# A change to a kernel

A Trainium2 kernel in raw Bass. Each change is traced through the code before it is run; then its result is given, and at the end why.

## The inputs

From the reference program:

~~~python
D_MODEL = 1024
BATCH = 1
SEQ = 1024
DEPTH = 2
N_META = 16
BLOCK_Q = 128
PAD = BLOCK_Q - N_META
HG_WIDTH = D_MODEL // 2
HG_HEADS = 4
HG_DK = HG_WIDTH // HG_HEADS
HG_DV = HG_WIDTH // HG_HEADS
HG_CHUNK = 64
DA_WIDTH = D_MODEL // 4
DA_HEADS = 4
DA_DV = DA_WIDTH // DA_HEADS
DA_DQK = DA_DV // 2
FX_WIDTH = D_MODEL // 4
FX_HEADS = 4
FX_DH = FX_WIDTH // FX_HEADS
MIX_WIDTH = HG_WIDTH + DA_WIDTH + FX_WIDTH
IN_SIZES = (HG_WIDTH, HG_WIDTH, HG_WIDTH, HG_WIDTH,
            DA_WIDTH, DA_WIDTH, DA_WIDTH,
            FX_WIDTH, FX_WIDTH, FX_WIDTH, FX_HEADS)
IN_WIDTH = sum(IN_SIZES)
N_GROUPS = 4
EXPERTS_PER_GROUP = 8
N_EXPERTS = N_GROUPS * EXPERTS_PER_GROUP
TOP_K = 2
D_EXPERT = D_MODEL // 2
MOE_BLOCK = 128
ROPE_THETA = 10000.0
EPS = 1e-6
NEG = -1e30
TINY = 1e-30
kernel_name = "hymba_hgrn2_diff_fox_hmoe"
_drawn_inputs = setup_inputs
def setup_inputs(seed: int = 0) -> dict:
    key = jax.random.key(seed)
    ks = jax.random.split(key, 20)
    nrm = jax.random.normal
    f32 = jnp.float32
    return {
        "x": nrm(ks[0], (BATCH, SEQ, D_MODEL), f32),
        "meta_tokens": nrm(ks[1], (N_META, D_MODEL), f32),
        "norm_mix": 1.0 + 0.02 * nrm(ks[2], (DEPTH, D_MODEL), f32),
        "w_in": nrm(ks[3], (DEPTH, D_MODEL, IN_WIDTH), f32) * D_MODEL ** -0.5,
        "hgrn_lb": 0.5 * nrm(ks[4], (DEPTH, HG_WIDTH), f32),
        "hgrn_norm": 1.0 + 0.02 * nrm(ks[5], (DEPTH, HG_DV), f32),
        "diff_lambda": 0.1 * nrm(ks[6], (DEPTH, 4, DA_DQK), f32),
        "diff_norm": 1.0 + 0.02 * nrm(ks[7], (DEPTH, DA_DV), f32),
        "fox_bias": 3.0 + 0.1 * nrm(ks[8], (DEPTH, FX_HEADS), f32),
        "fox_norm": 1.0 + 0.02 * nrm(ks[9], (DEPTH, FX_DH), f32),
        "w_out": nrm(ks[10], (DEPTH, MIX_WIDTH, D_MODEL), f32) * MIX_WIDTH ** -0.5,
        "norm_ffn": 1.0 + 0.02 * nrm(ks[11], (DEPTH, D_MODEL), f32),
        "w_group": nrm(ks[12], (DEPTH, D_MODEL, N_GROUPS), f32) * D_MODEL ** -0.5,
        "b_group": 0.01 * nrm(ks[13], (DEPTH, N_GROUPS), f32),
        "w_router": nrm(ks[14], (DEPTH, D_MODEL, N_EXPERTS), f32) * D_MODEL ** -0.5,
        "b_router": 0.01 * nrm(ks[15], (DEPTH, N_EXPERTS), f32),
        "w1": nrm(ks[16], (DEPTH, N_EXPERTS, D_MODEL, D_EXPERT), f32) * D_MODEL ** -0.5,
        "w3": nrm(ks[17], (DEPTH, N_EXPERTS, D_MODEL, D_EXPERT), f32) * D_MODEL ** -0.5,
        "w2": nrm(ks[18], (DEPTH, N_EXPERTS, D_EXPERT, D_MODEL), f32) * D_EXPERT ** -0.5,
        "norm_final": 1.0 + 0.02 * nrm(ks[19], (D_MODEL,), f32),
    }
def setup_inputs(seed=0):
    import zlib
    import numpy as np
    out = dict(_drawn_inputs(seed))
    spreads = {}
    factors = {'b_group': 3.755, 'b_router': 3.046, 'norm_final': 2.835}
    for name, (base, spread) in spreads.items():
        noise = np.random.default_rng([zlib.crc32(name.encode()), seed]).standard_normal(out[name].shape)
        drawn = base * np.exp(spread * noise) if base else spread * noise
        out[name] = __import__('jax').numpy.asarray(drawn.astype(out[name].dtype))
    for name, factor in factors.items():
        out[name] = (out[name] * factor).astype(out[name].dtype)
    return out
~~~

## The kernel

This version passes the check below. Parts that the changes do not touch are left out, as marked.

~~~python
import math
from contextlib import ExitStack
import numpy as np
import concourse.bass as bass
from concourse import mybir
F32 = mybir.dt.float32
I32 = mybir.dt.int32
F32R = mybir.dt.float32r
ALU = mybir.AluOpType
ACT = mybir.ActivationFunctionType
AX = mybir.AxisListType
D = 1024
SEQ = 1024
DEPTH = 2
META = 16
L = META + SEQ
P = 128
T = 1 + SEQ // P
KD = D // P
HEADS = 4
HW = 128
AW = 64
DQK = AW // 2
# ... lines 24 to 29 left out
EXPERTS = GROUPS * PER_GROUP
# ... lines 31 to 42 left out
LEVELS = [64, 32, 16, 8, 4, 2, 1]
NL = len(LEVELS) + 1
PHASES = 8
ONE = 1
def rows(j):
    return META if j == 0 else P
# ... lines 49 to 58 left out
def bundles(j):
    return [list(range(i, min(i + 4, j + 1))) for i in range(0, j + 1, 4)]
FIRST = [sum(len(bundles(i)) for i in range(j)) for j in range(T + 1)]
BUNDLES = FIRST[T]
ALL = 2 * HEADS
TILES = ALL * T
TURNS = ALL * BUNDLES
def maps_of(n):
    return 2 if n < HEADS else 1
UNITS = [(n, j, c) for n in range(ALL) for j in range(T) for c in range(maps_of(n))]
LAST = [max(u for u, (n, j, _) in enumerate(UNITS) if n * T + j == t) for t in range(TILES)]
def ahead(t):
    upto = [min(LAST[i] + 2, len(UNITS) - 1) for i in (t - 1, t) if i >= 0]
    return list(range((upto[0] if t else 1) + 1, upto[-1] + 1))
def first_turn(t):
    return t // T * BUNDLES + FIRST[t % T]
CUTS = [(0, 352), (352, 704), (704, L)]
PARTS = len(CUTS)
QA = [0]
QD = [0]
for n_ in range(ALL):
    QA.append(QA[-1] + (2 * PARTS if n_ < HEADS else 2 * PARTS + 1))
# ... lines 81 to 94 stand in the diff
    def begin(self, turn):
        self.turn, self.n = turn, 0
        self.last = (self.semaphore, self.base + turn * self.every)
    def made(self, instruction):
        self.n += 1
        instruction.then_inc(self.semaphore, 1)
        self.last = (self.semaphore, self.base + self.turn * self.every + self.n)
    def after(self, semaphore, value):
        self.last = (semaphore, ONE + value)
    def settle(self):
        self.engine.wait_ge(*self.last)
    def end(self):
        assert self.n == self.every, (self.semaphore, self.n, self.every)
def build(nc, A, out, stop=PHASES, depth=DEPTH):
    nc.disable_value_cache = True
    with ExitStack() as ctx:
        def sb(name, shape, dt=F32):
            return ctx.enter_context(nc.sbuf_tensor(name, shape, dt))
        from_one = []
        def signal(name):
            return ctx.enter_context(nc.semaphore(name))
        def sem(name):
            from_one.append(signal(name))
            return from_one[-1]
# ... lines 119 to 125 stand in the diff
        lb = sb("lb", [P, DEPTH, HEADS])
        rest = sb("rest", [P, DEPTH, HEADS])
        lbt = sb("lbt", [P, 3, HEADS])
        lamv = sb("lamv", [P, DEPTH, 4, DQK])
# ... lines 130 to 138 left out
        rstd = sb("rstd", [P, T])
        negmax = sb("negmax", [P, 2 * T])
        rowsum = sb("rowsum", [P, 2 * T])
        rinv = sb("rinv", [P, 2 * T])
        rneg = sb("rneg", [P, T])
# ... lines 144 to 146 left out
        pairs = sb("pairs", [1, 2], I32)
        pairs_f = sb("pairs_f", [1, 2])
        blk_expert = sb("blk_expert", [1, 2 * ROUNDS], I32)
        ARENA = 41456
# ... lines 151 to 157 stand in the diff
        uT = arena[:, 0:KD * L].rearrange("p (k n) -> p k n", k=KD)
        mix = arena[:, KD * L:KD * L + T * D].rearrange("p (j d) -> p j d", j=T)
# ... lines 160 to 162 left out
            def take(self, *shape, parts=P):
                n = int(np.prod(shape))
                assert self.at + n <= ARENA - P, (self.at + n, ARENA)
                v = arena[0:parts, self.at:self.at + n]
                self.at += n
                if len(shape) == 2:
                    v = v.rearrange("p (a b) -> p a b", a=shape[0])
                if len(shape) == 3:
                    v = v.rearrange("p (a b c) -> p a b c", a=shape[0], b=shape[1])
                return v
# ... lines 173 to 190 left out
        S = s.take(2, P)
# ... lines 192 to 197 left out
        sets = [[rounded[:, (4 * b + i) * L:(4 * b + i + 1) * L] for i in range(4)] for b in range(2)]
        def operands_of(n):
            return sets[(n + 1) % 2]
        sel_read = arena[:, SCRATCH + 4 * L:SCRATCH + 4 * L + 8 * P].rearrange("p (a n) -> p a n", a=8)
# ... lines 202 to 218 stand in the diff
        cos = s.take(L)
        sin = s.take(L)
        SK, SQ = cos, sin
# ... lines 222 to 233 stand in the diff
        uT2 = s.take(KD, L)
        mT = s.take(2, KD, P)
        s = Place(SCRATCH + D)
        w_r = s.take(KD, ROUTES)
        ones = s.take(P)
        earlier = s.take(P)
# ... lines 240 to 258 left out
        both = s.take(T, EXPERTS)
# ... lines 260 to 270 left out
        late = s.take(EXPERTS)
# ... lines 272 to 284 left out
        after = s.take(ROUNDS)
# ... lines 286 to 306 left out
        ps = ctx.enter_context(nc.psum_tensor("ps", [P, 8, 512], F32))
# ... lines 308 to 315 left out
        s_gamma, s_clean = signal("s_gamma"), signal("s_clean")
# ... lines 317 to 327 left out
        h_f, h_q, h_ig, h_igc = sem("h_f"), sem("h_q"), sem("h_ig"), sem("h_igc")
        h_gexp, h_clamped, h_logf, h_diff = sem("h_gexp"), sem("h_clamped"), sem("h_logf"), sem("h_diff")
        h_decay, h_factor, h_glast = sem("h_decay"), sem("h_factor"), sem("h_glast")
        h_lvl, h_at, h_ktT, h_ktTc = sem("h_lvl"), sem("h_at"), sem("h_ktT"), sem("h_ktTc")
        h_o, h_oc, h_ds, h_S = sem("h_o"), sem("h_oc"), sem("h_ds"), sem("h_S")
        h_eg, h_ss, h_rstd, h_out = sem("h_eg"), sem("h_ss"), sem("h_rstd"), sem("h_out")
        h_v, h_a = sem("h_v"), sem("h_a")
        t_w = [signal("t_w0"), signal("t_w1")]
        t_proj, t_raw, t_perm, t_rot = sem("t_proj"), sem("t_raw"), sem("t_perm"), sem("t_rot")
        t_parts, t_rep, t_qa, t_qd = sem("t_parts"), sem("t_rep"), sem("t_qa"), sem("t_qd")
        t_dk, t_dec = sem("t_dk"), signal("t_dec")
# ... lines 339 to 344 stand in the diff
        f_p, f_x, f_act, f_d = (sem(n) for n in ("f_p", "f_x", "f_act", "f_d"))
        p_w = signal("p_w")
        p_tp, p_ta, p_tv, p_mm, p_h = (sem(n) for n in ("p_tp", "p_ta", "p_tv", "p_mm", "p_h"))
        r_w, r_sc, r_done = signal("r_w"), signal("r_sc"), sem("r_done")
        r_turn = sem("r_turn")
        r_lg, r_v, r_exp, r_m, r_rank, r_cnt, r_dest, r_A, r_tot = (sem(n) for n in (
# ... lines 351 to 354 left out
        m_xt, m_xtc, m_h, m_e, m_v, m_g, m_gt, m_gtc, m_ya, m_yv = (sem(n) for n in (
# ... lines 356 to 363 left out
        def wait_alone(engine, semaphore, value):
            engine.wait_ge(semaphore, value)
            engine.sem_inc(passed, 1)
# ... lines 367 to 374 left out
        def _(sp):
            def load_gamma(row):
                sp.dma_start(gamma[:, :], row.partition_broadcast(P)).then_inc(s_gamma, 16)
# ... lines 378 to 392 left out
            with sp.Fori(0, depth) as layer:
                load_gamma(A["norm_mix"][layer])
                if stop > 1:
                    w = A["w_in"][layer].rearrange("(p k) c -> p k c", k=KD)
                    sp.dma_start(w_fq, w[:, :, 0:2 * HW]).then_inc(h_wfq, 16)
                    sp.dma_start(w_ig, w[:, :, 2 * HW:4 * HW]).then_inc(h_wig, 16)
                    sp.dma_start(masks, A["c_masks"]).then_inc(h_const, 16)
# ... lines 400 to 406 stand in the diff
                        w = A["w_in"][layer].rearrange("(p k) c -> p k c", k=KD)
                        sp.dma_start(w_qk[b], w[:, :, at:at + 2 * AW]).then_inc(t_w[b], 16)
                    load_qk(0)
                    load_qk(1)
                    with sp.Fori(1, HEADS) as head:
# ... lines 412 to 414 left out
                        sp.dma_start(w_fq, w[:, :, bass.ds(head * 4 * HW, 2 * HW)]).then_inc(h_wfq, 16)
                        wait_alone(sp, h_ig, ONE + t * T)
                        sp.dma_start(w_ig, w[:, :, bass.ds(head * 4 * HW + 2 * HW, 2 * HW)]).then_inc(h_wig, 16)
# ... lines 418 to 423 left out
                if stop > 2:
                    w = A["w_in"][layer].rearrange("(p k) c -> p k c", k=KD)
                    sp.dma_start(w_ff, w[:, :, BAND_FF:BAND_FF + HEADS]).then_inc(f_w, 16)
                    for dst, src in ((sel_read, "c_sel"), (swap, "c_swap"), (cos, "c_cos"), (sin, "c_sin"), (fx_c, "c_fx")):
                        sp.dma_start(dst, A[src]).then_inc(v_t, 16)
                    for n in (2, 3, 4, 5):
                        wait_alone(sp, t_proj, ONE + layer * ALL * PARTS + (n - 1) * PARTS)
                        load_qk(n)
                    wait_alone(sp, f_st, layer * 32 + 32)
                    wait_alone(sp, t_dk, ONE + layer * 3 + 2)
                    for head in range(HEADS):
# ... lines 435 to 443 stand in the diff
                    meet(sp, layer, 3)
                if stop > 5:
                    sp.dma_start(w_r, A["w_route"][layer].rearrange("(p k) c -> p k c", k=KD)).then_inc(r_w, 16)
                    sp.dma_start(b_r, A["b_route"][layer].partition_broadcast(P)).then_inc(r_w, 16)
                    for dst, src in ((earlier, "c_earlier"), (valid, "c_valid"), (first4, "c_first4"), (first8, "c_first8"),
                                     (blk_no, "c_blk_no")):
                        sp.dma_start(dst, A[src]).then_inc(r_w, 16)
# ... lines 451 to 482 left out
        def _(act):
            nc.scalar.preload_act_table_set("natural_log_exp_and_others")
            steps = [Steps(act, n_act[0], 2 * T), Steps(act, n_act[1], 2 * T), Steps(act, n_act[2], 2 * (T - 1))]
            def norm_stats(which, turn, j, count=T, first=0):
# ... lines 487 to 489 left out
                st.made(act.activation(lnss[0:r, j:j + 1], ss[0:r, j:j + 1], ACT.Ln, bias=eps[0:r, :],
                                       scale=1.0 / D))
# ... lines 492 to 494 left out
            def norm_copy(which, turn, j):
                r = rows(j)
                act.wait_ge(n_tp[which], ONE + turn * 2 * T + 2 * j + 1)
                act.activation((uT, uT2)[which][:, 0:4, cols(j)], ps[:, 2, :].rearrange("p (k n) -> p k n", k=4)[:, :, 0:r],
                               ACT.Copy).then_inc(n_ua[which], 1)
# ... lines 500 to 502 left out
            act.wait_ge(s_initd, 2)
            act.activation(lams[:, :, :], lams[:, :, :], ACT.Exp).then_inc(s_init, 1)
# ... lines 505 to 511 stand in the diff
                    act.wait_ge(t_proj, ONE + H0 + n * PARTS + x + 1)
                    act.wait_ge(t_parts, ONE + layer * HEADS * PARTS + n * PARTS + x)
                    act.activation(raw[:, 0:hi - lo], ps[:, 2, 0:hi - lo], ACT.Copy).then_inc(t_raw, 1)
                elif kind == "a":
                    done = layer * QA[ALL] + QA[n] + 2 * x
                    act.wait_ge(t_proj, ONE + H0 + n * PARTS + x + 1)
                    act.activation(ops[1][AW:2 * AW, lo:hi], ps[AW:2 * AW, 2, 0:hi - lo], ACT.Copy).then_inc(t_qa, 1)
                    act.wait_ge(t_qa, ONE + done + 1)
                    act.activation(ops[1][0:AW, lo:hi], ops[1].bitcast(F32)[AW:2 * AW, lo:hi], ACT.Copy)\
                       .then_inc(t_qa, 1)
                elif kind in "ce":
                    act.wait_ge(t_rep, ONE + layer * HEADS * 4 * PARTS + n * 4 * PARTS + 4 * x + (1 if kind == "c" else 3))
                    act.activation(ops[0 if kind == "c" else 2][:, lo:hi], ps[:, 2, 0:hi - lo], ACT.Copy)\
                       .then_inc(t_qa, 1)
# ... lines 526 to 529 left out
            def attend_act(layer):
                U0, G0, J0 = layer * len(UNITS), layer * TURNS, layer * TILES
                def exps(u):
# ... lines 533 to 540 stand in the diff
                    n, j = divmod(t, T)
                    g, tiles, r = first_turn(t) + b, bundles(j)[b], rows(j)
                    act.wait_ge(t_T, ONE + G0 + g + 1)
                    if g >= 3:
                        act.wait_ge(t_pv, ONE + G0 + g - 2)
                    wide_ = r if j == 0 else P * len(tiles)
# ... lines 547 to 583 stand in the diff
                act.activation(lnss[:, :], ss[:, :], ACT.Ln, bias=eps[:, :], scale=1.0 / width).then_inc(own, 1)
                act.wait_ge(own, ONE + turn + 1)
                act.activation(rstd[:, :], lnss[:, :], ACT.Exp, scale=-0.5).then_inc(done, 1)
# ... lines 587 to 758 left out
        def _(pe):
# ... lines 760 to 770 left out
            def project(dst, w, lo, hi):
                for a, b in chunks(L):
                    for k in range(KD):
                        mm = pe.matmul(dst[0:hi - lo, a:b], w[:, k, lo:hi], uT[:, k, a:b],
                                       start=(k == 0), stop=(k == KD - 1))
                return mm
            bank2 = []
# ... lines 778 to 796 stand in the diff
                    else:
                        bank2.append((t_qa, ONE + layer * QA[ALL] + QA[n] + 2 * x + 1))
                        bank2.append((t_qd, ONE + layer * QD[ALL] + QD[n] + x + 1))
                elif kind == "b":
                    pe.wait_ge(t_raw, ONE + layer * HEADS * PARTS + n * PARTS + x + 1)
                    pe.matmul(out, swap[:, :], raw[:, 0:hi - lo], start=True, stop=True).then_inc(t_perm, 1)
                    bank2.append((t_rot, ONE + layer * HEADS * PARTS + n * PARTS + x + 1))
                else:
                    g = "cdef".index(kind)
                    if g == 0:
                        pe.wait_ge(t_parts, ONE + layer * HEADS * PARTS + n * PARTS + x + 1)
                    pe.matmul(out, sel[:, 2 * g, :], xh[:, 0:hi - lo], start=True, stop=False)
                    pe.matmul(out, sel[:, 2 * g + 1, :], xl[:, 0:hi - lo], start=False, stop=True).then_inc(t_rep, 1)
                    if kind in "ce":
                        bank2.append((t_qa, ONE + layer * QA[ALL] + QA[n] + 2 * x + (1 if kind == "c" else 2)))
                    else:
                        bank2.append((t_qd, ONE + layer * QD[ALL] + QD[n] + 2 * x + (1 if kind == "d" else 2)))
            def attend_pe(layer):
                U0, G0, J0 = layer * len(UNITS), layer * TURNS, layer * TILES
                def scores(u):
                    n, j, c = UNITS[u]
                    r, wide_, side, ops = rows(j), META + P * j, side_of(u, j), operands_of(n)
                    if j == 0 and c == 0:
                        pe.wait_ge(t_qa, ONE + layer * QA[ALL] + QA[n + 1])
                        pe.wait_ge(t_qd, ONE + layer * QD[ALL] + QD[n + 1])
                    if n == HEADS and j == 0:
                        pe.wait_ge(t_dk, ONE + layer * 3 + 3)
                    if j == T - 1 and c == 0 and n + 1 < ALL:
                        for semaphore, value in bank2:
                            pe.wait_ge(semaphore, value)
                        bank2.clear()
                    if u >= 2:
                        pe.wait_ge(t_P, ONE + U0 + u - (0 if j == T - 1 and c == 1 else 1))
                    pairs_ = [(ops[2 * c], ops[2 * c + 1])] if n < HEADS else \
                        [(ops[0], ops[1]), (ops[0], ops[2]), (ops[3], DK)]
                    for x, y in pieces(side, wide_):
                        for i, (q, k) in enumerate(pairs_):
                            mm = pe.matmul(flat[0:r, side + x:side + y], q[:, cols(j)], k[:, x:y],
                                           start=(i == 0), stop=False, skip_group_check=True)
                        lo = max(x, cols(j).start)
                        if lo < y:
                            at = lo - cols(j).start
                            mm = pe.matmul(flat[0:r, side + lo:side + y], ident_r[:, 0:r], causal_r[:, at:at + y - lo],
                                           start=False, stop=True, skip_group_check=True)
                    mm.then_inc(t_S, 1)
                def turn_weights(t, b):
# ... lines 843 to 849 stand in the diff
                            pe.wait_ge(semaphore, ONE + value)
                    if g >= 2:
                        if j == 0:
                            wait_alone(pe, t_WT, ONE + G0 + g - 1)
                        else:
                            pe.wait_ge(t_WT, ONE + G0 + g - 1)
                    for m, i in enumerate(bundles(j)[b]):
                        mm = pe.transpose(ps[0:rows(i), 5 + g % 2, m * P:m * P + r],
                                          weights_in(n, j, 0)[0:r, cols(i)], ident[0:r, 0:r])
# ... lines 859 to 899 stand in the diff
                meet(pe, layer, 0)
# ... lines 901 to 1117 left out
        def _(pool):
# ... lines 1119 to 1161 left out
        def _(v):
# ... lines 1163 to 1214 left out
            st.settle()
            st.end()
# ... lines 1217 to 1223 stand in the diff
            def squares(st, x, sq, ready, turn):
                st.settle()
                st.made(v.tensor_tensor(sq, x, x, ALU.mult))
                st.settle()
                v.tensor_reduce(ss[:, :], sq, AX.X, ALU.add).then_inc(ready, 1)
                st.after(ready, turn + 1)
# ... lines 1230 to 1236 stand in the diff
                    v.wait_ge(t_perm, ONE + H0 + x + 1)
                    v.tensor_tensor(rot[:, 0:wide_], ps[:, 2, 0:wide_], sin[:, lo:hi], ALU.mult).then_inc(t_rot, 1)
                    st.made(v.tensor_tensor(raw[:, 0:wide_], raw[:, 0:wide_], cos[:, lo:hi], ALU.mult))
# ... lines 1240 to 1263 left out
            def attend_dve(layer):
                U0, G0, J0, st = layer * len(UNITS), layer * TURNS, layer * TILES, ats
                def peak(u):
                    n, j, c = UNITS[u]
                    r, wide_, side, at = rows(j), META + P * j, side_of(u, j), 2 * j + c
                    v.wait_ge(t_S, ONE + U0 + u + 1)
                    v.tensor_reduce(negmax[0:r, at:at + 1], flat[0:r, side:side + wide_], AX.X, ALU.max, negate=True)\
                     .then_inc(t_max, 1)
                def join(t):
                    n, j = divmod(t, T)
# ... lines 1274 to 1282 stand in the diff
                    v.scalar_tensor_tensor(out=E1[0:r, 0:wide_], in0=E2[0:r, 0:wide_], scalar=rneg[0:r, j:j + 1],
                                           in1=E1[0:r, 0:wide_], op0=ALU.mult, op1=ALU.add).then_inc(t_W, 1)
                def turned(t, b):
                    n, j = divmod(t, T)
                    g, tiles, r = first_turn(t) + b, bundles(j)[b], rows(j)
                    v.wait_ge(t_T, ONE + G0 + g + 1)
                    v.wait_ge(t_pv, ONE + G0 + g - 2)
                    wide_ = r if j == 0 else P * len(tiles)
                    v.tensor_copy(WT[0:r, g % 3, 0:wide_], ps[0:r, 5 + g % 2, 0:wide_]).then_inc(t_WT, 1)
                def mixed(n):
# ... lines 1293 to 1337 stand in the diff
                        v.tensor_scalar(SQ, SQ, 0.0, fx_c[:, 1:2], ALU.mult, ALU.add).then_inc(t_dk, 1)
                    if n == HEADS - 1 and j == 5:
# ... lines 1340 to 1345 stand in the diff
            with v.Fori(0, depth) as layer:
                v.wait_ge(s_gamma, layer * 32 + 16)
# ... lines 1348 to 1353 left out
                if stop > 1:
                    v.memset(ig[:, 0, :], 0.0).then_inc(s_clean, 1)
# ... lines 1356 to 1358 left out
                    with v.Fori(0, HEADS) as head:
# ... lines 1360 to 1383 left out
                        def halves(x, li, part):
                            n = LEVELS[li]
                            lo = 0 if n < META else META
# ... lines 1387 to 1425 left out
                        def within(j):
                            r = rows(j)
                            v.wait_ge(h_lvl, ONE + t * T + j + 1)
                            lo = 0 if j else sum(n >= META for n in LEVELS)
# ... lines 1430 to 1461 left out
                        v.tensor_tensor(mix[:, :, bass.ds(head * HW, HW)], oh, eg, ALU.mult).then_inc(h_out, 1)
# ... lines 1463 to 1465 left out
                if stop > 2:
                    wait_alone(v, v_t, layer * 80 + 80)
                    v.tensor_copy(sel, sel_read).then_inc(s_clean, 1)
# ... lines 1469 to 1476 stand in the diff
                    v.tensor_copy(ffx[:, 512:1024], ps[64:64 + HEADS, 0, :]).then_inc(f_d, 1)
                    v.tensor_copy(ffx[:, 1024:L], ps[0:HEADS, 1, 0:META]).then_inc(f_d, 1)
                    v.wait_ge(f_d, ONE + layer * 8 + 3)
                    v.tensor_scalar(ffx, ffx, fbias[:, bass.ds(layer, 1)], None, ALU.add).then_inc(f_x, 1)
# ... lines 1481 to 1500 left out
                if stop > 4:
                    def copy_mT(j):
                        v.wait_ge(p_tp, ONE + layer * 2 * T + 2 * j + 2)
                        v.wait_ge(p_mm, ONE + layer * T + max(j - 1, 0))
# ... lines 1505 to 1510 stand in the diff
                        if j + 1 < T:
                            copy_mT(j + 1)
                        v.wait_ge(p_mm, ONE + layer * T + j + 1)
                        v.tensor_tensor(h[0:r, j, :], h[0:r, j, :], bigps[j % 2][0:r, 0:D], ALU.add)\
# ... lines 1515 to 1701 left out
def constants():
# ... lines 1703 to 1720 left out
    scale = np.where(n < AW, f(DQK) ** f(-0.5), f(1)).astype(f)[:, None]
    c["c_cos"] = (np.cos(ang)[n % (DQK // 2)] * scale).astype(f)
    c["c_sin"] = (np.sin(ang)[n % (DQK // 2)] * scale).astype(f)
    sel = np.zeros((P, 8, P), f)
# ... lines 1725 to 1751 left out
def layout(inputs):
    a = {k: np.ascontiguousarray(v) for k, v in inputs.items()}
    hg, at = HEADS * HW, HEADS * AW
    q0, f0, i0, g0 = 0, hg, 2 * hg, 3 * hg
# ... lines 1756 to 1784 left out
~~~

## The check

Each version is built for the chip and then run in the instruction-level simulator with its race detector on. The run must end, and the outputs must be finite and agree with the reference within bounds. A version can fail by a data race, a semaphore race, a deadlock, NaN or inf, wrong values, a read of memory that it has not written, or a refusal by the build. The simulator fills memory that was never written with NaN and refuses most reads of bytes that still belong to an earlier tile.

## Change 1, to the kernel above

~~~diff
--- before.py
+++ after.py
@@ -81,14 +81,18 @@
     QD.append(QD[-1] + (2 * PARTS if n_ < HEADS else PARTS))
 ORDER_DA = ["a0", "b0", "a1", "c0", "d0", "e0", "f0", "b1", "a2", "c1", "d1", "e1", "f1", "b2", "c2", "d2", "e2", "f2"]
 DURING_V = {(j, s): ORDER_DA[2 * j + s] for j in range(T) for s in range(2)}
-DURING_DA = {(0, 0): "a0", (0, 2): "b0", (1, 0): "a1", (1, 1): "c0", (1, 2): "d0", (2, 0): "e0", (2, 1): "f0",
-             (2, 2): "b1", (3, 0): "a2", (3, 1): "c1", (3, 2): "d1", (4, 0): "e1", (4, 1): "f1", (4, 2): "b2",
-             (5, 0): "c2", (5, 2): "d2", (6, 0): "e2", (6, 2): "f2"}
-DURING_FX = {(0, 0): "a0", (1, 0): "a1", (2, 0): "a2"}
+PLAN_DA = {0: ["a0.0", "a0.1", "a0.2", "a0.3", "b0"], 2: ["a1.0", "a1.1", "a1.2", "a1.3", "c0"],
+           3: ["d0", "e0", "f0", "b1", None], 4: ["a2.0", "a2.1", "a2.2", "a2.3", "c1"],
+           5: ["d1", "e1", "f1", "b2", None], 6: ["c2", "d2", "e2", "f2", None]}
+PLAN_FX = {0: ["a0.0", "a0.1", "a0.2", "a0.3", None], 2: ["a1.0", "a1.1", "a1.2", "a1.3", None],
+           4: ["a2.0", "a2.1", "a2.2", "a2.3", None]}
+POINTS = 5
 def piece_at(n, j, slot):
+    if n >= 1 and j == 1:
+        return {3: "o", 4: "g"}.get(slot)
     if n + 1 >= ALL:
         return None
-    return (DURING_DA if n + 1 < HEADS else DURING_FX).get((j, slot))
+    return (PLAN_DA if n + 1 < HEADS else PLAN_FX).get(j, [None] * POINTS)[slot]
 class Steps:
     def __init__(self, engine, semaphore, every, base=0):
         self.engine, self.semaphore, self.every, self.base = engine, semaphore, every, ONE + base
@@ -119,7 +123,9 @@
         h = sb("h", [P, T, D])
         ident = sb("ident", [P, P])
         causal = sb("causal", [P, P])
-        gamma = sb("gamma", [P, D])
+        with nc.sbuf_tensor("gamma", [P, D], F32) as gamma:
+            pass
+        gamma_r = sb("gamma_r", [P, D], F32R)
         gain_hg = sb("gain_hg", [P, DEPTH, HW])
         gain_da = sb("gain_da", [P, DEPTH, AW])
         gain_fx = sb("gain_fx", [P, DEPTH, AW])
@@ -151,7 +157,7 @@
         with nc.sbuf_tensor("arena", [P, ARENA], F32) as arena:
             pass
         SCRATCH = KD * L + T * D
-        ROUNDED = 8 * L + 2 * 352 + 10 * P + 3 * L
+        ROUNDED = 9 * L + 2 * P + 3 * L
         below = sb("below", [P, SCRATCH])
         rounded = sb("rounded", [P, ROUNDED], F32R)
         above = sb("above", [P, ARENA - SCRATCH - ROUNDED])
@@ -202,17 +208,18 @@
         at = 8 * L
         wide = CUTS[0][1]
         xh, xl = rounded[:, at:at + wide], rounded[:, at + wide:at + 2 * wide]
-        sel = rounded[:, at + 2 * wide:at + 2 * wide + 8 * P].rearrange("p (a n) -> p a n", a=8)
+        rot = arena[:, SCRATCH + at + wide:SCRATCH + at + 2 * wide]
         DK = rounded[:, at:at + L]
-        at += 2 * wide + 8 * P
+        sel = gamma_r[:, :].rearrange("p (a n) -> p a n", a=8)
+        at += L
         causal_r, ident_r = (rounded[:, at + i * P:at + (i + 1) * P] for i in range(2))
         at += 2 * P
         dh, dl = (rounded[0:HEADS, at + i * L:at + (i + 1) * L] for i in (1, 2))
         assert at + 3 * L == ROUNDED
         s = Place(SCRATCH + at)
-        powers = [s.take(L) for _ in range(3)]
+        powers = [s.take(L) for _ in range(4)]
         ffx = powers[0][0:HEADS]
-        raw, rot = s.take(wide), s.take(wide)
+        raw = s.take(wide)
         V = s.take(T, 2 * HEADS * AW)
         WT = s.take(3, 512)
         fl = WT.rearrange("p a b -> p (a b)")[0:HEADS, 0:L]
@@ -222,12 +229,19 @@
         swap = s.take(P)
         w_ff = s.take(KD, HEADS)
         fx_c = s.take(1 + 1 + HEADS)
-        ah = [s.take(T, AW), s.take(T, AW)]
+        OT = s.take(4 * P + META)
+        ah = s.take(T, AW)
+        rinv_a = s.take(2, 2 * T)
         w_qk = [mix[:, 0:KD, D - 2 * P + b * P:D - P + b * P] for b in range(2)]
         def weights_in(n, j, c):
+            t = n * T + j
             if n < HEADS:
-                return powers[2] if c else powers[(n * T + j) % 2]
-            return powers[(0, 2, 1)[(n * T + j - HEADS * T) % 3]]
+                return powers[3] if c else powers[t % 3]
+            return powers[(0, 3, 1, 2)[(t - HEADS * T) % 4]]
+        def turned_out(j):
+            if j == 0:
+                return OT[0:AW, 4 * P:4 * P + META]
+            return OT[(j - 1) % 2 * AW:(j - 1) % 2 * AW + AW, (j - 1) // 2 * P:(j - 1) // 2 * P + P]
         s = Place(0)
         w_o = s.take(KD, D)
         s = Place(SCRATCH + 8 * D)
@@ -339,6 +353,7 @@
         t_S, t_max, t_P, t_W = sem("t_S"), sem("t_max"), sem("t_P"), sem("t_W")
         t_T, t_WT, t_pv, t_oc = sem("t_T"), sem("t_WT"), sem("t_pv"), sem("t_oc")
         t_ss, t_rstd, t_out = sem("t_ss"), sem("t_rstd"), sem("t_out")
+        t_row, t_ah = sem("t_row"), sem("t_ah")
         t_v, t_a = sem("t_v"), sem("t_a")
         v_w, v_t, v_p, v_c = signal("v_w"), signal("v_t"), sem("v_p"), sem("v_c")
         f_w, f_st = signal("f_w"), signal("f_st")
@@ -400,7 +415,6 @@
                     sp.dma_start(reset, A["c_reset"].partition_broadcast(P)).then_inc(h_const, 16)
                 meet(sp, layer, 0)
                 if stop > 1:
-                    load_gamma(A["norm_ffn"][layer])
                     def load_qk(n):
                         b = n % 2 if n < HEADS + 2 else 1
                         at = BAND_DA + n * 2 * AW
@@ -435,9 +449,11 @@
                         rows_of = decay_rows[0:2, head:head + 1].rearrange("a h n -> a (h n)")
                         sp.dma_start(SK[32 * head + 2:32 * head + 4], rows_of).then_inc(t_dec, 16)
                         sp.dma_start(SQ[32 * head:32 * head + 2], rows_of).then_inc(t_dec, 16)
+                    wait_alone(sp, t_dk, ONE + layer * 3 + 3)
                     for n in (6, 7):
                         wait_alone(sp, t_proj, ONE + layer * ALL * PARTS + n * PARTS)
                         load_qk(n)
+                    load_gamma(A["norm_ffn"][layer])
                     wait_alone(sp, t_proj, ONE + layer * ALL * PARTS + ALL * PARTS)
                     sp.dma_start(w_o, A["w_out"][layer].rearrange("(k p) c -> p k c", p=P)).then_inc(p_w, 16)
                     meet(sp, layer, 2)
@@ -505,7 +521,10 @@
             def piece_act(layer, n, piece):
                 if piece is None:
                     return
-                kind, x = piece[0], int(piece[1])
+                kind = piece[0]
+                if kind in "og" or piece.endswith((".0", ".1", ".2")):
+                    return
+                x = int(piece[1])
                 (lo, hi), H0 = CUTS[x], layer * ALL * PARTS
                 ops = operands_of(n)
                 if kind == "a" and n < HEADS:
@@ -533,8 +552,8 @@
                     n, j, c = UNITS[u]
                     t, r, wide_, side, at = n * T + j, rows(j), META + P * j, side_of(u, j), 2 * j + c
                     act.wait_ge(t_max, ONE + U0 + u + 1)
-                    if c == 0 and t >= 2:
-                        act.wait_ge(t_T, ONE + G0 + first_turn(t - 1 if t <= HEADS * T else t - 2))
+                    if c == 0 and t >= 3:
+                        act.wait_ge(t_T, ONE + G0 + first_turn(t - 2 if t <= HEADS * T else t - 3))
                     act.activation(weights_in(n, j, c)[0:r, 0:wide_], flat[0:r, side:side + wide_], ACT.Exp,
                                    bias=negmax[0:r, at:at + 1], accum_out=rowsum[0:r, at:at + 1]).then_inc(t_P, 1)
                 def turned(t, b):
@@ -547,37 +566,37 @@
                     act.activation(WT[0:r, g % 3, 0:wide_], ps[0:r, 5 + g % 2, 0:wide_], ACT.Copy).then_inc(t_WT, 1)
                 def copy_out(t):
                     n, j = divmod(t, T)
-                    r, at = rows(j), t % 8 * AW
-                    act.wait_ge(t_W, ONE + J0 + t + 1)
+                    at = t % 2 * P
                     act.wait_ge(t_pv, ONE + G0 + first_turn(t + 1))
-                    if j == 0 and n >= 2:
-                        act.wait_ge(t_out, ONE + layer * ALL + n - 1)
-                    act.activation(ah[n % 2][0:r, j, :], ps[0:r, 7, at:at + AW], ACT.Copy,
-                                   scale=rinv[0:r, 2 * j:2 * j + 1]).then_inc(t_oc, 1)
+                    if j == 0 and n:
+                        act.wait_ge(t_row, ONE + (layer * ALL + n) * 2)
+                    act.activation(turned_out(j), ps[0:AW, 7, at:at + rows(j)], ACT.Copy).then_inc(t_oc, 1)
                 exps(0)
                 exps(1)
-                for t in range(TILES):
+                for t in range(TILES + 2):
                     n, j = divmod(t, T)
-                    if j == 1 and n >= 1:
+                    if j == 2 and 1 <= n < ALL:
                         head_rstd(t_ss, t_a, t_rstd, layer * ALL + n - 1, AW)
-                    new = ahead(t)
+                    new = ahead(t) if t < TILES else []
+                    mine = 1 <= t <= TILES and (t - 1) // T < HEADS
                     if new:
                         exps(new[0])
-                    if t:
-                        copy_out(t - 1)
-                    if n < HEADS:
-                        turned(t, 0)
                     piece_act(layer, n + 1, piece_at(n, j, 0))
+                    if t >= 2:
+                        copy_out(t - 2)
+                    piece_act(layer, n + 1, piece_at(n, j, 1))
+                    if mine:
+                        turned(t - 1, 0)
                     for u in new[1:]:
                         exps(u)
-                    piece_act(layer, n + 1, piece_at(n, j, 1))
-                    if n < HEADS:
-                        for b in range(1, len(bundles(j))):
-                            turned(t, b)
                     piece_act(layer, n + 1, piece_at(n, j, 2))
-                    if n >= HEADS - 1 and n + 1 < ALL and j == (6 if n < HEADS else 4):
+                    piece_act(layer, n + 1, piece_at(n, j, 3))
+                    if mine:
+                        for b in range(1, len(bundles((t - 1) % T))):
+                            turned(t - 1, b)
+                    piece_act(layer, n + 1, piece_at(n, j, 4))
+                    if HEADS - 1 <= n < ALL - 1 and j == (6 if n < HEADS else 5):
                         decay_act(layer, n + 1)
-                copy_out(TILES - 1)
                 head_rstd(t_ss, t_a, t_rstd, layer * ALL + ALL - 1, AW)
             def head_rstd(ready, own, done, turn, width):
                 act.wait_ge(ready, ONE + turn + 1)
@@ -778,19 +797,36 @@
             def piece_pe(layer, n, piece):
                 if piece is None:
                     return
-                kind, x = piece[0], int(piece[1])
+                kind = piece[0]
+                for semaphore, value in bank2:
+                    wait_alone(pe, semaphore, value)
+                bank2.clear()
+                if kind in "og":
+                    done = (layer * ALL + n - 2) * 2
+                    if kind == "o":
+                        wait_alone(pe, t_oc, ONE + layer * TILES + (n - 1) * T)
+                        pe.transpose(ps[0:META, 2, 0:AW], OT[0:AW, 4 * P:4 * P + META], ident[0:AW, 0:AW])\
+                          .then_inc(t_row, 1)
+                    else:
+                        for p in range(4):
+                            mm = pe.transpose(ps[:, 2, p * P:(p + 1) * P], OT[:, p * P:(p + 1) * P], ident[:, :])
+                        mm.then_inc(t_row, 1)
+                    bank2.append((t_ah, ONE + done + (1 if kind == "o" else 2)))
+                    return
+                x = int(piece[1])
                 (lo, hi), ops = CUTS[x], operands_of(n)
                 out = ps[:, 2, 0:hi - lo]
-                for semaphore, value in bank2:
-                    pe.wait_ge(semaphore, value)
-                bank2.clear()
+                part = [2 * int(piece[3]), 2 * int(piece[3]) + 1] if "." in piece else range(KD)
                 if kind == "a":
                     b = n % 2 if n < HEADS + 2 else 1
                     nth = n // 2 + 1 if n < HEADS + 2 else n - 2
-                    if x == 0:
+                    if x == 0 and 0 in part:
                         pe.wait_ge(t_w[b], layer * (48 if b == 0 else 80) + nth * 16)
-                    for k in range(KD):
-                        mm = pe.matmul(out, w_qk[b][:, k, :], uT[:, k, lo:hi], start=(k == 0), stop=(k == KD - 1))
+                    for k in part:
+                        mm = pe.matmul(out, w_qk[b][:, k, :], uT[:, k, lo:hi], start=(k == 0), stop=(k == KD - 1),
+                                       skip_group_check=True)
+                    if KD - 1 not in part:
+                        return
                     mm.then_inc(t_proj, 1)
                     if n < HEADS:
                         bank2.append((t_raw, ONE + layer * HEADS * PARTS + n * PARTS + x + 1))
@@ -843,7 +879,7 @@
                     n, j = divmod(t, T)
                     g, r, c0 = first_turn(t) + b, rows(j), LAST[t] - maps_of(n) + 1
                     if b == 0:
-                        semaphore, value = (t_W, J0 + t + 1) if n < HEADS else (t_P, U0 + c0 + 1)
+                        semaphore, value = (t_W, layer * HEADS * T + t + 1) if n < HEADS else (t_P, U0 + c0 + 1)
                         if j == 0:
                             wait_alone(pe, semaphore, ONE + value)
                         else:
@@ -859,41 +895,43 @@
                     mm.then_inc(t_T, 1)
                 def outputs(t, b):
                     n, j = divmod(t, T)
-                    g, r, at = first_turn(t) + b, rows(j), t % 8 * AW
-                    if j == 0:
-                        wait_alone(pe, t_WT, ONE + G0 + g + 1)
-                    else:
-                        pe.wait_ge(t_WT, ONE + G0 + g + 1)
+                    g, r, at = first_turn(t) + b, rows(j), t % 2 * P
+                    wait_alone(pe, t_WT, ONE + G0 + g + 1)
                     if b == 0 and t:
-                        if j == 0:
-                            wait_alone(pe, t_oc, ONE + J0 + t)
-                        else:
-                            pe.wait_ge(t_oc, ONE + J0 + t)
+                        wait_alone(pe, t_oc, ONE + J0 + t)
                     for m, i in enumerate(bundles(j)[b]):
-                        mm = pe.matmul(ps[0:r, 7, at:at + AW], WT[0:rows(i), g % 3, m * P:m * P + r],
-                                       V[0:rows(i), i, n * AW:(n + 1) * AW], start=(i == 0), stop=(i == j),
+                        mm = pe.matmul(ps[0:AW, 7, at:at + r], V[0:rows(i), i, n * AW:(n + 1) * AW],
+                                       WT[0:rows(i), g % 3, m * P:m * P + r], start=(i == 0), stop=(i == j),
                                        skip_group_check=True)
                     mm.then_inc(t_pv, 1)
                 scores(0)
                 scores(1)
-                for t in range(TILES):
+                for t in range(TILES + 2):
                     n, j = divmod(t, T)
-                    new = ahead(t)
+                    new = ahead(t) if t < TILES else []
                     late = new[1:] if n < HEADS and j == T - 2 else []
-                    for u in new[:len(new) - len(late)]:
-                        scores(u)
+                    if new:
+                        scores(new[0])
                     piece_pe(layer, n + 1, piece_at(n, j, 0))
-                    if t:
-                        outputs(t - 1, len(bundles((t - 1) % T)) - 1)
-                    turn_weights(t, 0)
+                    if t >= 2:
+                        outputs(t - 2, len(bundles((t - 2) % T)) - 1)
                     piece_pe(layer, n + 1, piece_at(n, j, 1))
-                    for b in range(1, len(bundles(j))):
-                        turn_weights(t, b)
-                        outputs(t, b - 1)
+                    if 1 <= t <= TILES:
+                        turn_weights(t - 1, 0)
+                    piece_pe(layer, n + 1, piece_at(n, j, 2))
+                    if not late:
+                        for u in new[1:]:
+                            scores(u)
+                    piece_pe(layer, n + 1, piece_at(n, j, 3))
+                    if 1 <= t <= TILES:
+                        for b in range(1, len(bundles((t - 1) % T))):
+                            turn_weights(t - 1, b)
+                            outputs(t - 1, b - 1)
                     for u in late:
                         scores(u)
-                    piece_pe(layer, n + 1, piece_at(n, j, 2))
-                outputs(TILES - 1, len(bundles(T - 1)) - 1)
+                    piece_pe(layer, n + 1, piece_at(n, j, 4))
+                piece_pe(layer, ALL + 1, "o")
+                piece_pe(layer, ALL + 1, "g")
             with pe.Fori(0, depth) as layer:
                 for j in range(T):
                     norm_turn(0, layer, j)
@@ -1217,7 +1255,7 @@
             v.memset(lbt[:, 2, 0:1], 0.0).then_inc(s_initd, 2)
             v.wait_ge(s_initd, 5)
             hg = Steps(v, h_v, 35)
-            ats = Steps(v, t_v, 160)
+            ats = Steps(v, t_v, 196)
             rs = Steps(v, r_v, 93)
             ms = Steps(v, m_v, 3)
             cs = Steps(v, v_own, T, base=15)
@@ -1230,7 +1268,21 @@
             def piece_dve(layer, n, piece):
                 if piece is None:
                     return
-                kind, x = piece[0], int(piece[1])
+                kind = piece[0]
+                if piece.endswith((".0", ".1", ".2")):
+                    return
+                if kind in "og":
+                    done, scale = (layer * ALL + n - 2) * 2, rinv_a[:, n % 2, 0:2 * T:2]
+                    v.wait_ge(t_row, ONE + done + (1 if kind == "o" else 2))
+                    if kind == "o":
+                        v.tensor_scalar(ah[0:META, 0, :], ps[0:META, 2, 0:AW], scale[0:META, 0:1], None, ALU.mult)\
+                         .then_inc(t_ah, 1)
+                    else:
+                        v.tensor_tensor(ah[:, 1:T, :], ps[:, 2, 0:(T - 1) * AW].rearrange("p (j w) -> p j w", w=AW),
+                                        scale[:, 1:T].unsqueeze(2).to_broadcast([P, T - 1, AW]), ALU.mult)\
+                         .then_inc(t_ah, 1)
+                    return
+                x = int(piece[1])
                 (lo, hi), st, ops = CUTS[x], ats, operands_of(n)
                 wide_, H0 = hi - lo, layer * HEADS * PARTS + n * PARTS
                 if kind == "b":
@@ -1274,9 +1326,10 @@
                     r, wide_ = rows(j), META + P * j
                     E1, E2 = weights_in(n, j, 0), weights_in(n, j, 1)
                     v.wait_ge(t_P, ONE + U0 + LAST[t] + 1)
-                    st.made(v.reciprocal(rinv[0:r, 2 * j:2 * j + 2], rowsum[0:r, 2 * j:2 * j + 2]))
+                    inverse = rinv_a[0:r, n % 2, 2 * j:2 * j + 2]
+                    st.made(v.reciprocal(inverse, rowsum[0:r, 2 * j:2 * j + 2]))
                     st.settle()
-                    st.made(v.scalar_tensor_tensor(out=rneg[0:r, j:j + 1], in0=rinv[0:r, 2 * j + 1:2 * j + 2],
+                    st.made(v.scalar_tensor_tensor(out=rneg[0:r, j:j + 1], in0=inverse[:, 1:2],
                                                    scalar=neglam_l[0:r, :], in1=rowsum[0:r, 2 * j:2 * j + 1],
                                                    op0=ALU.mult, op1=ALU.mult))
                     st.settle()
@@ -1293,45 +1346,49 @@
                     at = 4 * HW + n * AW
                     return mix[:, :, at:at + AW]
                 def finish_squares(n):
-                    v.wait_ge(t_oc, ONE + J0 + n * T + T)
+                    v.wait_ge(t_ah, ONE + (layer * ALL + n + 1) * 2)
                     if n >= HEADS:
                         v.wait_ge(t_proj, ONE + layer * ALL * PARTS + min(n + 2, ALL) * PARTS)
-                    st.made(v.tensor_tensor(mixed(n), ah[n % 2], ah[n % 2], ALU.mult))
+                    st.made(v.tensor_tensor(mixed(n), ah, ah, ALU.mult))
                     st.settle()
                     v.tensor_reduce(ss[:, :], mixed(n), AX.X, ALU.add).then_inc(t_ss, 1)
                     st.after(t_ss, layer * ALL + n + 1)
                 def finish(n):
                     v.wait_ge(t_rstd, ONE + layer * ALL + n + 1)
                     gains = gain_da if n < HEADS else gain_fx
-                    st.made(v.tensor_tensor(ah[n % 2], ah[n % 2], rstd[:, :].unsqueeze(2).to_broadcast([P, T, AW]),
+                    st.made(v.tensor_tensor(ah, ah, rstd[:, :].unsqueeze(2).to_broadcast([P, T, AW]),
                                             ALU.mult))
                     st.settle()
-                    v.tensor_tensor(mixed(n), ah[n % 2], gains[:, bass.ds(layer, 1), :].to_broadcast([P, T, AW]),
+                    v.tensor_tensor(mixed(n), ah, gains[:, bass.ds(layer, 1), :].to_broadcast([P, T, AW]),
                                     ALU.mult).then_inc(t_out, 1)
                 peak(0)
                 peak(1)
-                for t in range(TILES):
+                for t in range(TILES + 1):
                     n, j = divmod(t, T)
-                    new = ahead(t)
+                    new = ahead(t) if t < TILES else []
+                    mine = t >= 1 and (t - 1) // T >= HEADS
                     if new:
                         peak(new[0])
+                    piece_dve(layer, n + 1, piece_at(n, j, 0))
                     if n < HEADS:
                         join(t)
-                    else:
+                    elif t < TILES:
                         v.wait_ge(t_P, ONE + U0 + LAST[t] + 1)
-                        v.reciprocal(rinv[0:rows(j), 2 * j:2 * j + 1], rowsum[0:rows(j), 2 * j:2 * j + 1]).then_inc(t_W, 1)
-                        turned(t, 0)
+                        st.made(v.reciprocal(rinv_a[0:rows(j), n % 2, 2 * j:2 * j + 1], rowsum[0:rows(j), 2 * j:2 * j + 1]))
+                    piece_dve(layer, n + 1, piece_at(n, j, 1))
+                    if mine:
+                        turned(t - 1, 0)
                     for u in new[1:]:
                         peak(u)
-                    piece_dve(layer, n + 1, piece_at(n, j, 0))
-                    piece_dve(layer, n + 1, piece_at(n, j, 1))
-                    if n >= HEADS:
-                        for b in range(1, len(bundles(j))):
-                            turned(t, b)
                     piece_dve(layer, n + 1, piece_at(n, j, 2))
-                    if n >= 1 and j == 0:
+                    piece_dve(layer, n + 1, piece_at(n, j, 3))
+                    if mine:
+                        for b in range(1, len(bundles((t - 1) % T))):
+                            turned(t - 1, b)
+                    piece_dve(layer, n + 1, piece_at(n, j, 4))
+                    if 1 <= n < ALL and j == 1:
                         finish_squares(n - 1)
-                    if n >= 1 and j == 1:
+                    if 1 <= n < ALL and j == 2:
                         finish(n - 1)
                     if n == HEADS - 1 and j == 0:
                         v.tensor_scalar(SK, SK, 0.0, fx_c[:, 0:1], ALU.mult, ALU.add).then_inc(t_dk, 1)
@@ -1340,6 +1397,8 @@
                         v.wait_ge(t_rep, ONE + (layer + 1) * HEADS * 4 * PARTS)
                         v.wait_ge(t_dec, layer * 2 * HEADS * 16 + 2 * HEADS * 16)
                         v.tensor_copy(DK, SK).then_inc(t_dk, 1)
+                piece_dve(layer, ALL + 1, "o")
+                piece_dve(layer, ALL + 1, "g")
                 finish_squares(ALL - 1)
                 finish(ALL - 1)
                 v.wait_ge(t_out, ONE + layer * ALL + ALL)
@@ -1469,8 +1528,8 @@
                     v.tensor_copy(ident_r, ident[:, :]).then_inc(s_clean, 1)
                     v.tensor_copy(causal_r, causal[:, :]).then_inc(s_clean, 1)
                     v.tensor_copy(neglam_l[:, :], neglam[:, bass.ds(layer, 1)]).then_inc(s_clean, 1)
-                    for b in range(2):
-                        v.memset(ah[b][:, 0, :], 0.0).then_inc(s_clean, 1)
+                    v.memset(ah[:, 0, :], 0.0).then_inc(s_clean, 1)
+                    v.memset(rinv_a, 1.0).then_inc(s_clean, 1)
                     wait_alone(v, s_clean, layer * CLEANS + 8)
                     v.wait_ge(f_p, ONE + layer + 1)
                     v.tensor_copy(ffx[:, 0:512], ps[0:HEADS, 0, :]).then_inc(f_d, 1)
@@ -1505,6 +1564,7 @@
                         v.tensor_copy(mT[:, j % 2, 4:8, 0:rows(j)],
                                       ps[:, 7, :].rearrange("p (k n) -> p k n", k=4)[:, :, 0:rows(j)])\
                          .then_inc(p_tv, 1)
+                    v.wait_ge(s_gamma, layer * 32 + 32)
                     copy_mT(0)
                     for j in range(T):
                         r = rows(j)
~~~

### Trace

1. The diff, in order.
- `PLAN_DA`, `PLAN_FX`, `piece_at`: five slots per tile, "a" pieces cut in four, new pieces "o" and "g" at j == 1.
- `gamma_r`: an F32R name over gamma's bytes; `sel` moves there. `ROUNDED` is recut, `rot` lies over `xl`, and `DK` covers `xh`/`xl`.
- `powers` has four entries; `OT`, a single `ah` and `rinv_a` are laid out.
- `t_row`, `t_ah` are added. The norm_ffn load moves behind `t_dk`.
- ACT: the `t_T` distance grows, `copy_out` goes to `OT`, the loop is `range(TILES + 2)`.
- PE: split projections, "o"/"g" transposes into bank 2, `t_W` recounted, outputs transposed in bank 7, loop `range(TILES + 2)` plus a tail.
- DVE: "o"/"g" scaling, 196 steps, `finish` one tile later, loop `range(TILES + 1)` plus a tail, two memsets, one gamma wait.

2. Space. `ROUNDED` goes from 11L+1984 to 12L+256, a change of -688 words with L = 1040. The takes change by +1040 (powers), -352 (rot), +528 (OT), -576 (ah), +36 (rinv_a), which is +676. The net is -12 words, so `Place` still fits. `at` ends at 9L+2P and `at + 3 * L == ROUNDED` holds.

3. Is `sel` overwritten by gamma too early? The load follows `wait_alone(sp, t_dk, ONE + layer * 3 + 3)`. The third `t_dk` increment is on `v.tensor_copy(DK, SK)`, behind `t_rep` at `(layer + 1) * HEADS * 4 * PARTS`, which counts every matmul reading `sel`. The same wait frees `xh`/`xl` for `DK`. The reader of the new gamma gets `v.wait_ge(s_gamma, layer * 32 + 32)`. This closes.

4. Can `rot` hit a read of `xl`? DVE writes `rot` after `t_perm` for b(x+1). PE issues that matmul after its bank2 waits, which include the `t_qd` evacuation of f(x), itself after `t_rep`. The old `xl` has been read by then.

5. Layout of "g". `turned_out(j)` puts j=1 at partitions 0-63 and j=2 at 64-127 of columns 0-127, and so on up to j=8. Transposing block p gives columns (2p)*64 for j=2p+1 and (2p+1)*64 for j=2p+2, so tile j lands at (j-1)*64, as `rearrange("p (j w) -> p j w", w=AW)` reads it. Four blocks fill 512 columns, one bank. Tile 0 gives 16 rows by 64. The `rinv_a` parity matches: piece number n+1 and head n-1 agree mod 2. Row padding of tile 0 is covered by the memsets of `ah` and `rinv_a`.

6. Counts. FX reciprocals become `st.made`: 4 heads times 9 tiles is 36, and 160+36 = 196. `t_W` now counts 36 per layer and PE waits `layer * HEADS * T + t + 1`. `s_clean` keeps two increments. All agree.

7. Bank 2 against scores of j = 8. For n = 7, `n + 1 < ALL` is false, so PE skips the bank2 waits although "g" ran at j = 1. Does DVE still read bank 2? `finish_squares(6)` at (7,1) waits for that `t_ah`, and the later peaks follow on DVE. PE's scores(7,8) wait on `t_P` of tile (7,6), whose exp waited for its peak. The chain closes. In the other direction, a0.0 at j=0 follows `scores(new[0])`, which waits for the j=8 exps of the previous head.

8. Number of "o"/"g" pieces on each engine. `piece_at` begins `if n >= 1 and j == 1: return {3: "o", 4: "g"}.get(slot)`, ahead of `if n + 1 >= ALL: return None`.
- PE loops over `range(TILES + 2)`: TILES = 8*9 = 72, so t = 72 and 73. `divmod(73, 9)` is (8, 1). Slot 3 gives `piece_pe(layer, 9, "o")` and slot 4 gives "g".
- After the loop PE runs `piece_pe(layer, ALL + 1, "o")` and "g", again with number 9.
- In-loop heads n = 1..8 give 16 increments of `t_row`, and the tail gives 2 more: 18 per layer.
- DVE loops over `range(TILES + 1)`, last t = 72, (8, 0), where `piece_at` gives None. Its tail runs "o" and "g" once: 16 increments of `t_ah`.

9. Does the doubling hang layer 0? The first pair at t = 73 waits for `t_oc` at 72 tiles, which ACT's `copy_out(71)` supplies at its own t = 73. DVE's tail answers both. The second pair then finds bank2's `t_ah` already reached, transposes the same `OT` again and raises `t_row` to count 18. No wait is left hanging.

10. Layer 1. Every wait assumes 16 per layer: `done = (layer * ALL + n - 2) * 2`. At (n=1, j=1) the piece number is 2, so done = 16. DVE waits for `t_row` at ONE+17 for "o" and ONE+18 for "g". The counter already stands at ONE+18 from layer 0. Both waits pass at once, although this layer's transposes will be increments 19 and 20. The printed code shows no reset; the layer-scaled targets of every semaphore here count on across the loop.

11. Does anything else hold DVE back? Before "o" at that tile DVE passes `join(10)`, which needs exps, and `peak`, which needs scores. None depends on PE's "o" transpose, placed after `turn_weights(t - 1, 0)` and the new scores. The other new condition, `t_oc`, is waited on by PE, not by DVE. So DVE's `ps[0:META, 2, 0:AW]` read and PE's transpose into bank 2 are unordered. The Trainium skill's PSUM page says two engines on one bank and quadrant at once raise a collision, and requires a semaphore guard per bank.

12. ACT's `t_row` wait is early too. `copy_out` at (1, 0) in layer 1 waits for `t_row` at ONE+18, already met, so this wait does not make writes to `OT` follow PE's reads of head 0. Every later head in layer 1 is two counts early as well.

13. Weighing. Layouts, space, step counts and the moved gamma load hold. The doubled last pair leaves `t_row` two counts high, and with depth 2 the second layer loses the order between transposes and their readers. The increments come from one engine in order, so this is a stale but well-defined wait rather than competing increments. The expected first report is an unordered access to PSUM bank 2 or `OT` in layer 1; wrong values would only follow behind it.

Verdict before the run: it fails with a data race (chance of passing: 6 in 100).

### Result

The version failed with a data race.

~~~text
PsumBankConflict: PSUM bank conflict (core 0): PE WRITE(ps) and the earlier DVE READ(ps) both use PSUM bank 2, partitions 0-31, and nothing orders them: the earlier instruction is DVE instruction #1652 and engine PE is only synchronized with DVE instructions through #1646.
Prior Instruction I-14971 : DVE TensorTensor wait:S[t_row]>=R[DVE_tmp_14968] out=[dt.float32@arena_set+40646:[[41456, 128], [1, 512]]] in=[dt.float32@ps_set+1024:[[4096, 128], [1, 512]], dt.float32@arena_set+41160:[[41456, 128], [2, 8], [0, 64]]] op=AluOpType.mult  update:S[t_ah]++1
Current Instruction I-7406 :  PE Matmult out=[dt.float32@ps_set+1024:[[4096, 16], [1, 64]]] in=[dt.float32@ident_set:[[128, 64], [1, 64]], dt.float32@arena_set+40566:[[41456, 64], [1, 16]]] start_tensor_calc=True stop_tensor_calc=True is_transpose=True tile_size=(64, 32) tile_position=(0, 0)  update:S[t_row]++1
~~~

## Trying a fix

Steps 8 to 11 found this. The PE write of `[[4096, 16], [1, 64]]` is an "o" transpose. DVE #1652, which waits on `t_row`, is an even-numbered "g" (scale at 41160), likely layer 1's first, released early by layer 0's 18 increments. PE knows DVE only through #1646.

~~~diff
--- before.py
+++ after.py
@@ -89,5 +89,5 @@
 POINTS = 5
 def piece_at(n, j, slot):
-    if n >= 1 and j == 1:
+    if 1 <= n < ALL and j == 1:
         return {3: "o", 4: "g"}.get(slot)
     if n + 1 >= ALL:
~~~

With the bound, t = 73 gives None and PE's tail runs the last pair once, so `t_row` and `t_ah` both rise by 16 per layer and the layer-scaled waits of DVE and ACT match again. The tail still waits for `t_oc` of all 72 tiles, supplied by `copy_out(71)`. No space or step count changes. The remaining risk is a fault in layer 1 or in the values, which the failed run did not reach. Chance of passing: 88 in 100.

The patched version passed the check.

The run confirms that one bounded line clears the conflict and that both layers finish with right values in the simulator; the patched version was not run on a chip. It cures the fault. The wait targets now match the increments that PE makes, no wait is added, and only a redundant repeat of the last head's "o" and "g" transposes is given up. Dropping PE's two tail calls instead would also leave one pair.

## Why change 1 failed

The rule that decides the case is the PSUM page's in the Trainium skill: two engines on one bank and quadrant must be kept apart by a semaphore. A wait for at least a count gives that order only while the counter cannot reach the count from earlier work.

Before the change these lines needed no such handshake: PE wrote each head's outputs to bank 7 with rows on the partitions, and ACT's `copy_out` put them straight into `ah` behind `t_pv`.

By the code and the PSUM page a chip could be harmed too: where DVE runs ahead it would scale old bank 2 contents, and an overlap would raise `PSUM_COLLISION`.

The trace in hindsight. Step 8 decided it: PE makes 16 `t_row` increments in the loop and 2 in the tail, while DVE makes 14 and 2 of `t_ah`. Steps 10 and 11 carried this to the reported bank.

Step 9 is imprecise on the second pair. When PE's tail "o" begins, bank2 holds `t_ah` at ONE+16 for layer 0, which DVE's tail "g" supplies, so PE may have to wait there. Its conclusion of no hang stands.

The result settles the doubt in step 13 between `OT` and bank 2: bank 2 was reported first. Step 12's early `t_row` wait in `copy_out` was not reported. The patched version lacks the early wait, because the target ONE+18 in layer 1 then needs two increments of that layer.

To carry over. When a change lengthens one engine's loop past the last tile or adds a tail call, evaluate the slot function at the extra trips on each engine and compare increments per layer with the multiplier in every wait.
